# A change to a kernel

A Trainium2 kernel in Tile. Each change is traced through the code before it is run; then its result is given, and at the end why.

## The inputs

From the reference program:

~~~python
D_MODEL = 1024
BATCH = 1
SEQ = 512
DEPTH = 1
EPS = 1e-6
CONV_WIDTH = D_MODEL
CONV_K = 3
GDN_HEADS = 8
GDN_DK = 128
GDN_DV = 128
GDN_CONV_K = 4
GDN_CHUNK = 64
GDN_QK = GDN_HEADS * GDN_DK
GDN_VW = GDN_HEADS * GDN_DV
D_FF = 256 * ((8 * D_MODEL // 3 + 255) // 256)
FFN_CONV_K = 3
IN_SPLITS = (CONV_WIDTH, CONV_WIDTH, CONV_WIDTH, GDN_QK, GDN_QK, GDN_VW, GDN_VW, GDN_HEADS, GDN_HEADS, D_MODEL, D_MODEL)
IN_WIDTH = sum(IN_SPLITS)
kernel_name = "hybrid_shortconv_gdn_gated_merge_convffn"
_drawn_inputs = setup_inputs
def setup_inputs(seed: int = 0) -> dict:
    key = jax.random.key(seed)
    ks = jax.random.split(key, 16)
    f32 = jnp.float32
    nrm = lambda k, shape, scale: jax.random.normal(k, shape, f32) * scale
    x = jax.random.normal(ks[0], (BATCH, SEQ, D_MODEL), f32)
    norm_mix_g = 1.0 + nrm(ks[1], (DEPTH, D_MODEL), 0.02)
    w_in = nrm(ks[2], (DEPTH, D_MODEL, IN_WIDTH), D_MODEL ** -0.5)
    conv_a_w = nrm(ks[3], (DEPTH, CONV_K, CONV_WIDTH), CONV_K ** -0.5)
    gdn_conv_w = nrm(ks[4], (DEPTH, GDN_CONV_K, 2 * GDN_QK + GDN_VW), GDN_CONV_K ** -0.5)
    gdn_A_log = jnp.log(jax.random.uniform(ks[5], (DEPTH, GDN_HEADS), f32, 1.0, 16.0))
    dt = jnp.exp(jax.random.uniform(ks[6], (DEPTH, GDN_HEADS), f32, np.log(1e-3), np.log(1e-1)))
    gdn_dt_bias = dt + jnp.log(-jnp.expm1(-dt))
    gdn_norm_g = 1.0 + nrm(ks[7], (DEPTH, GDN_DV), 0.02)
    w_a_out = nrm(ks[8], (DEPTH, CONV_WIDTH, D_MODEL), CONV_WIDTH ** -0.5)
    w_b_out = nrm(ks[9], (DEPTH, GDN_VW, D_MODEL), GDN_VW ** -0.5)
    w_o = nrm(ks[10], (DEPTH, D_MODEL, D_MODEL), D_MODEL ** -0.5)
    norm_ffn_g = 1.0 + nrm(ks[11], (DEPTH, D_MODEL), 0.02)
    w_up = nrm(ks[12], (DEPTH, D_MODEL, 2 * D_FF), D_MODEL ** -0.5)
    ffn_conv_w = nrm(ks[13], (DEPTH, FFN_CONV_K, 2 * D_FF), FFN_CONV_K ** -0.5)
    w_down = nrm(ks[14], (DEPTH, D_FF, D_MODEL), D_FF ** -0.5)
    norm_final_g = 1.0 + nrm(ks[15], (D_MODEL,), 0.02)
    return {"x": x, "norm_mix_g": norm_mix_g, "w_in": w_in, "conv_a_w": conv_a_w,
            "gdn_conv_w": gdn_conv_w, "gdn_A_log": gdn_A_log, "gdn_dt_bias": gdn_dt_bias,
            "gdn_norm_g": gdn_norm_g, "w_a_out": w_a_out, "w_b_out": w_b_out, "w_o": w_o,
            "norm_ffn_g": norm_ffn_g, "w_up": w_up, "ffn_conv_w": ffn_conv_w, "w_down": w_down,
            "norm_final_g": norm_final_g}
def setup_inputs(seed=0):
    import zlib
    import numpy as np
    out = dict(_drawn_inputs(seed))
    spreads = {}
    factors = {'gdn_norm_g': 8.0, 'norm_ffn_g': 4.185, 'norm_final_g': 2.856}
    for name, (base, spread) in spreads.items():
        noise = np.random.default_rng([zlib.crc32(name.encode()), seed]).standard_normal(out[name].shape)
        drawn = base * np.exp(spread * noise) if base else spread * noise
        out[name] = __import__('jax').numpy.asarray(drawn.astype(out[name].dtype))
    for name, factor in factors.items():
        out[name] = (out[name] * factor).astype(out[name].dtype)
    return out
~~~

## The kernel

This version passes the check below. Parts that the changes do not touch are left out, as marked.

~~~python
from collections import deque
from contextlib import ExitStack
import concourse.bass as bass
import concourse.tile as tile
from concourse import mybir
from concourse.masks import make_identity
from concourse._compat import with_exitstack
F32 = mybir.dt.float32
F32R = mybir.dt.float32r
AF = mybir.ActivationFunctionType
ALU = mybir.AluOpType
PSUM = bass.MemoryType.PSUM
DRAM = bass.MemoryType.DRAM
P = 128
S = 512
NT = S // P
D = 1024
ND = D // P
H = 8
DFF = 2816
NF = DFF // P
NA = NF - ND
EPS = 1e-6
C_BG, C_CG, C_XV, C_Q, C_K, C_V, C_Z, C_GA, C_GB = range(0, 36, 4)
GW = 256
Y_V, Y_T, Y_G, Y_N, Y_E, SLAB = 4, 17, 16, 3, 4, 4
Y_F = (5,4,4,2)
WARM = 3
WQ = 11
class Task:
    def __init__(self, gen):
        self.gen, self.done, self.mark = gen, False, 0
    def step(self):
        if not self.done:
            got = next(self.gen, self)
            if got is self:
                self.done = True
            elif got is not None:
                self.mark = got
    def until(self, mark):
        while not self.done and self.mark < mark:
            self.step()
    def finish(self):
        while not self.done:
            self.step()
@with_exitstack
def layer_kernel(ctx, tc, x, norm_mix_g, w_in, w_ab, conv_a_w, gdn_conv_w, gdn_A_log, gdn_dt_bias,
                 gdn_norm_g, w_a_out, w_b_out, w_o, norm_ffn_g, w_up, ffn_conv_w, w_down,
                 norm_final_g, out):
    nc = tc.nc
    pe, act, dve, pool = nc.tensor, nc.scalar, nc.vector, nc.gpsimd
    x2 = x[0]
    out2 = out[0]
    ps = ctx.enter_context(tc.tile_pool(name="ps", bufs=8, space=PSUM))
    dram = ctx.enter_context(tc.tile_pool(name="dram", bufs=1, space=DRAM))
    const = ctx.enter_context(tc.tile_pool(name="const", bufs=1))
    wp = ctx.enter_context(tc.tile_pool(name="wp", bufs=2))
    cnt = [0]
    def nm(s):
        cnt[0] += 1
        return f"{s}{cnt[0]}"
    def bank():
        return ps.tile([P, 512], F32, tag="ps", name=nm("ps"))
    chains, mids, backs, evacs, splits, sums_of = (deque() for _ in range(6))
    nmm = [0]
    def advance(queue, n):
        while n and queue:
            queue[0].step()
            if queue[0].done:
                queue.popleft()
            else:
                n -= 1
    def tick():
        advance(backs, 1)
        advance(mids, 1)
        advance(chains, 1)
        advance(evacs, 2)
        advance(splits, 1)
        advance(sums_of, 1)
    def drain(queue):
        while queue:
            advance(queue, 1)
    def mm(o, a, b, start, stop, free=False):
        pe.matmul(o, lhsT=a, rhs=b, start=start, stop=stop, skip_group_check=free)
        nmm[0] += o.shape[-1]
        if nmm[0] >= SLAB * S:
            nmm[0] -= SLAB * S
            tick()
    KO = (0, 2, 4, 6, 1, 3, 5, 7)
    def mm3(o, pairs, first=True, free=False):
        n = len(pairs)
        for i, (ah, al, bh, bl) in enumerate(pairs):
            mm(o, ah, bl, first and i == 0, False, free)
            mm(o, al, bh, False, False, free)
        for i, (ah, al, bh, bl) in enumerate(pairs):
            mm(o, ah, bh, False, i == n - 1, free)
    class Block:
        def __init__(self, src, quarter=(4, P)):
            self.src, self.quarter = src, quarter
            self.raw, self.ready = None, False
            self.wh, self.wl = {}, {}
        def load(self):
            if self.raw is not None:
                return
            self.raw = wp.tile([P, 4, *self.quarter], F32, tag="raw", bufs=2, name=nm("raw"))
            nc.sync.dma_start(out=self.raw, in_=self.src())
        def part(self, name, src):
            wh = self.wh[name] = wp.tile([P, *self.quarter], F32R, tag="wh", bufs=WQ, name=nm("wh"))
            wl = self.wl[name] = wp.tile([P, *self.quarter], F32R, tag="wl", bufs=WQ, name=nm("wl"))
            act.copy(out=wh, in_=src)
            dve.tensor_tensor(out=wl, in0=src, in1=wh.bitcast(F32), op=ALU.subtract)
        def split(self):
            if self.ready:
                return
            self.ready = True
            for q in range(4):
                self.part(q, self.raw[:, q])
                yield
    class SumBlock(Block):
        def split(self):
# ... lines 121 to 124 left out
            def to(q, a, b, op):
                dve.tensor_tensor(out=r[q], in0=a, in1=b, op=op)
# ... lines 127 to 144 left out
            yield
    def run_jobs(jobs):
        jobs[1][0].load()
        for i, (block, use) in enumerate(jobs):
            Task(block.split()).finish()
            drain(splits)
            if i + 1 < len(jobs):
                splits.append(Task(jobs[i + 1][0].split()))
            if i + 2 < len(jobs):
                jobs[i + 2][0].load()
            use(block.wh, block.wl)
    def piece(w, j, k):
        hk = k // (ND // 2)
        return w[(0, 1)[hk] if j == 0 else (3, 2)[hk]][:, k % (ND // 2)]
    def products(o, wh, wl, j, x_, lo=0, hi=S, order=KO):
        mm3(o[:, lo:hi], [(piece(wh, j, k), piece(wl, j, k), x_[0][:, k, lo:hi], x_[1][:, k, lo:hi])
                          for k in order])
    def col_job(w, i, xs, consume, pre=None):
        def use(wh, wl):
            if pre:
                pre()
            x_ = xs() if callable(xs) else xs
            for j in range(GW // P):
                o = bank()
                products(o, wh, wl, j, x_)
                evacs.append(Task(consume(j, o)))
        return Block(lambda: w[i]), use
# ... lines 172 to 178 left out
        def to(i, dst, a, c):
            dve.tensor_tensor(out=dst, in0=a, in1=c, op=ALU.subtract)
            yield
            act.copy(out=ts[0][:, i], in_=dst)
            dve.tensor_tensor(out=ts[1][:, i], in0=dst, in1=ts[0][:, i].bitcast(F32), op=ALU.subtract)
            yield
            yield
# ... lines 186 to 189 left out
    def sum_job(w, i, xs, sums, consume, place, pre=None):
        def use(wh, wl):
            if pre:
                pre()
            drain(sums_of)
            x_, ts = xs() if callable(xs) else xs, sums()
            A, B, C = bank(), bank(), bank()
            L, R = slice(0, HS), slice(HS, S)
            dst = place()
            u, v = scratch("u"), scratch("v")
            def times(o, form, b, first):
                mm3(o, [(wh[form][:, k], wl[form][:, k], b[0][:, k], b[1][:, k]) for k in range(ND // 2)],
                    first, not first)
            def quarter(K, T):
                return [x_[e][:, K * 4:K * 4 + 4, T * HS:T * HS + HS] for e in range(2)]
            def t(i_):
                return [ts[e][:, i_] for e in range(2)]
            def s12():
                act.copy(out=u[:, L], in_=A[:, L])
                dve.tensor_tensor(out=u[:, R], in0=A[:, R], in1=u[:, L], op=ALU.add)
                yield
            def s43():
                dve.tensor_tensor(out=v.rearrange("p (t c) -> p t c", t=2),
                                  in0=B.rearrange("p (t c) -> p t c", t=2),
                                  in1=u[:, R].unsqueeze(1).broadcast_to([P, 2, HS]), op=ALU.add)
                yield
            def outs():
                dve.tensor_tensor(out=dst[:, HS:HS + S], in0=C, in1=v, op=ALU.add)
                yield
                dve.tensor_tensor(out=dst[:, HS + S:], in0=B[:, L], in1=v[:, R], op=ALU.add)
                yield
            def last():
                act.copy(out=dst[:, L], in_=A[:, L])
                yield
                for j in range(2):
                    yield from consume(j, dst[:, j * S:(j + 1) * S])
# ... lines 226 to 240 left out
    def split(dst, idx, src):
        act.copy(out=dst[0][:, idx], in_=src)
        dve.tensor_tensor(out=dst[1][:, idx], in0=src, in1=dst[0][:, idx].bitcast(F32), op=ALU.subtract)
    def conv(dst, src, wcol, taps):
        act.activation(out=dst, in_=src, func=AF.Copy, scale=wcol(taps - 1))
        for j in range(taps - 2, -1, -1):
            sh = taps - 1 - j
            dve.scalar_tensor_tensor(out=dst[:, sh:], in0=src[:, :S - sh], scalar=wcol(j),
                                     in1=dst[:, sh:], op0=ALU.mult, op1=ALU.add)
            yield
    ident = const.tile([P, P], F32, name="ident")
    make_identity(nc, ident)
    nhalf = const.tile([P, 8], F32, name="nhalf")
    pool.memset(nhalf, -0.5)
    phalf = const.tile([P, 8], F32, name="phalf")
    pool.memset(phalf, 0.5)
    wA = const.tile([P, P], F32, name="wA")
    wF = const.tile([P, 133], F32, name="wF")
    room = {}
    def scratch(tag):
        return room["pool"].tile([P, S], F32, tag=tag, bufs=2, name=nm(tag))
    def pair_out():
        return room["pool"].tile([P, 2 * S], F32, tag="o", bufs=room.get("o", 3), name=nm("o"))
    p1 = ExitStack()
    hp = p1.enter_context(tc.tile_pool(name="hp", bufs=1))
    hT = [hp.tile([P, ND, S], F32R, tag=f"h{i}", name=f"hT{i}") for i in range(2)]
    yb = hp.tile([P, ND, S], F32, name="yb")
    p2 = ExitStack()
    gs = p2.enter_context(tc.tile_pool(name="gs", bufs=1))
    small = lambda n: gs.tile([P, 32], F32, name=n)
    beta, negG, neG, eG, kdv, eGl = (small(n) for n in ("beta", "negG", "neG", "eG", "kdv", "eGl"))
    gtd = dram.tile([32, P], F32, name="gtd")
    ucd = [dram.tile([4, 8, 32, 32], F32, name=f"ucd{p}") for p in range(4)]
    tbd = [dram.tile([4, 8, 32, 32], F32, name=f"tbd{p}") for p in range(4)]
    k_block = Block(lambda: w_in[C_K])
    HS = S // 2
    def ab_products(o, lo, hi):
        for i in (0, 1):
            for k in KO:
                mm(o[0:32, lo:hi], ab2[:, k, :], hT[i][:, k, lo:hi], i == 0 and k == KO[0],
                   i == 1 and k == KO[-1])
    def ab_split():
        raw = ab_raw
        act.copy(out=ab2[:, :, 0:16], in_=raw)
        dve.tensor_tensor(out=ab2[:, :, 16:32], in0=raw, in1=ab2[:, :, 0:16].bitcast(F32), op=ALU.subtract)
    TTf = gs.tile([P, 8, P], F32, name="TTf")
    T64 = gs.tile([64, 8, 64], F32, name="T64")
    triu = gs.tile([P, P], F32, name="triu")
    ones = gs.tile([P, P], F32, name="ones")
    full = gs.tile([P, P], F32, name="mfull")
    mask16 = gs.tile([P, 32], F32, name="mask16")
    nlow = gs.tile([64, 16, 16], F32, name="nlow")
# ... lines 293 to 314 left out
    with tc.tile_pool(name="st1", bufs=1) as st1:
        rt = st1.tile([P, NT], F32, name="rt")
        ab2 = gs.tile([P, ND, 32], F32R, name="ab2")
        warm = st1.tile([P, S], F32, name="warm")
        dve.memset(warm, 0.0)
        act.activation(out=rt[:, 0:1], in_=nhalf[:, 0:1], func=AF.Exp)
        xts = []
        halves = [slice(0, D), slice(0, D // 2), slice(D // 2, D)]
        def load_x(t):
            xt = st1.tile([P, D], F32, tag="xt", bufs=4, name=nm("xt"))
            for sl in halves[:1] if t > 1 else halves[1:]:
                nc.sync.dma_start(out=xt[:, sl], in_=x2[t * P:(t + 1) * P, sl])
            xts.append(xt)
        load_x(0)
        load_x(1)
        wr = st1.tile([P, P], F32, name="wr")
# ... lines 331 to 333 left out
        ab_raw = st1.tile([P, ND, 16], F32, name="ab_raw")
# ... lines 335 to 338 left out
        dtb = gs.tile([P, H], F32, name="dtb")
        nc.sync.dma_start(out=dtb, in_=gdn_dt_bias[0].partition_broadcast(P))
        alg = gs.tile([P, H], F32, name="alg")
        nc.sync.dma_start(out=alg, in_=gdn_A_log[0].partition_broadcast(P))
        fr = ffn_conv_w.rearrange("o j (c p) -> (o j c) p", p=P)
        wr2 = st1.tile([66, P], F32, name="wr2")
        nc.sync.dma_start(out=wr2, in_=fr[0:66])
        wr3 = st1.tile([67, P], F32, name="wr3")
# ... lines 347 to 352 left out
        sst = st1.tile([P, 2 * NT], F32, name="sst")
        xrs = {}
        def norm_x(t):
            sq = st1.tile([P, D], F32, tag="sq", bufs=2, name=nm("sq"))
            parts = halves[:1] if t > 1 else halves[1:]
            for i, sl in enumerate(parts):
                acc = sst[:, 2 * t + i:2 * t + i + 1]
                act.activation(out=sq[:, sl], in_=xts[t][:, sl], func=AF.Square, accum_out=acc)
                if i:
                    dve.scalar_tensor_tensor(out=rt[:, t:t + 1], in0=acc, scalar=1.0 / D, in1=rt[:, t:t + 1],
                                             op0=ALU.mult, op1=ALU.add)
                else:
                    dve.tensor_scalar(rt[:, t:t + 1], acc, 1.0 / D, EPS, op0=ALU.mult, op1=ALU.add)
            pool.tensor_tensor(out=rt[:, t:t + 1], in0=rt[:, t:t + 1], in1=nhalf[:, 0:1], op=ALU.pow)
        def scale_x(t):
            xr = xrs[t] = st1.tile([P, D], F32, tag="xr", bufs=2, name=nm("xr"))
            for sl in halves[:1] if t > 1 else halves[1:]:
                dve.tensor_scalar(xr[:, sl], xts[t][:, sl], rt[:, t:t + 1], None, op0=ALU.mult)
        def turn_x(t, bs):
            for k in range(ND):
                c = (k % 2) * HS + (t % 2) * P
                pe.transpose(out=bs[k // 2][:, c:c + P], in_=xrs[t][:, k * P:(k + 1) * P], identity=ident)
        def out_x(lo, bs):
            for ks in ((0, 2, 4, 6), (1, 3, 5, 7)):
                for lw in range(2):
                    for k in ks:
                        g = wA[:, 120 + k:121 + k]
                        src = bs[k // 2][:, (k % 2) * HS:(k % 2 + 1) * HS]
                        hh = hT[0][:, k, lo:lo + HS]
                        if lw == 0:
                            act.activation(out=hh, in_=src, func=AF.Copy, scale=g)
                        else:
                            dve.scalar_tensor_tensor(out=hT[1][:, k, lo:lo + HS], in0=src, scalar=g,
                                                     in1=hh.bitcast(F32), op0=ALU.mult, op1=ALU.subtract)
        bs = [bank() for _ in range(ND // 2)]
        with tc.manual_schedule(engines={mybir.EngineType.DVE, mybir.EngineType.Activation, mybir.EngineType.Pool}):
            pe.transpose(out=po[:, 0:P], in_=wr, identity=ident)
            norm_x(0)
# ... lines 391 to 423 left out
    gd = p2.enter_context(tc.tile_pool(name="gd", bufs=1))
    def hn(ap):
        return ap.rearrange("p (h n) -> p h n", n=NT)
    def prep(pr):
        Dm = gd.tile([P, 8, P], F32, tag="Dm", name=nm("Dm"))
        nc.sync.dma_start(out=Dm, in_=gtd[8 * pr:8 * pr + 8, :].partition_broadcast(P))
        pool.affine_select(out=Dm, in_=Dm, compare_op=ALU.is_ge, fill=-1e30, base=0,
                           pattern=[[0, 8], [1, P]], channel_multiplier=-1)
        Dms[pr] = Dm
    def exps(pr):
        Dm = Dms[pr]
        for f in range(8):
            tc.keep_in_program_order(
                act.activation(out=Dm[:, f, :], in_=Dm[:, f, :], func=AF.Exp,
                               bias=negG[:, 8 * pr + f:8 * pr + f + 1]))
    Dms = {}
    def gates_chain(o):
        abT = gd.tile([P, S], F32, tag="cv", bufs=3, name="abT")[0:32]
# ... lines 442 to 447 left out
        abv = gd.tile([P, 16, NT], F32, name="abv")
        dve.tensor_copy(out=abv, in_=ab4[:, 16:32])
        dve.tensor_tensor(out=abv, in0=abv, in1=ab4[:, 0:16], op=ALU.add)
        T = lambda n: gd.tile([P, 32], F32, tag=n, name=nm(n))
        u, t, z, q, g = T("u"), T("t"), T("z"), T("q"), T("g")
        dve.tensor_tensor(out=hn(u), in0=abv[:, 0:8, :], in1=dtb.unsqueeze(2).broadcast_to([P, H, NT]), op=ALU.add)
        tc.keep_in_program_order(act.activation(out=hn(beta), in_=abv[:, 8:16, :], func=AF.Exp, scale=-1.0))
        tc.keep_in_program_order(act.activation(out=alg, in_=alg, func=AF.Exp))
        dve.tensor_scalar(t, u, -1.0, None, op0=ALU.mult)
        dve.tensor_tensor(out=t, in0=t, in1=u, op=ALU.min)
        tc.keep_in_program_order(act.activation(out=t, in_=t, func=AF.Exp))
        yield
        pool.tensor_scalar(beta, beta, 1.0, None, op0=ALU.add)
# ... lines 461 to 486 left out
        dve.tensor_tensor(out=kdv, in0=Gl, in1=G, op=ALU.subtract)
        act.activation(out=kdv, in_=kdv, func=AF.Exp)
        act.activation(out=eGl, in_=Gl, func=AF.Exp)
        act.activation(out=eG, in_=G, func=AF.Exp)
        dve.tensor_scalar(neG, eG, -1.0, None, op0=ALU.mult)
        yield
        o4 = bank()
        pe.transpose(out=o4[0:32, 0:P], in_=G, identity=ident)
        GT = gd.tile([32, P], F32, name="GT")
# ... lines 496 to 498 left out
    def use_ab():
        ab_products(o_ab, HS, S)
        chains.append(Task(gates_chain(o_ab)))
    def bc(ap, n):
        return ap.unsqueeze(2).broadcast_to([P, ap.shape[1], n])
    def flat(ap):
        return ap.rearrange("p f c -> p (f c)")
    VREAD, SCANNED = 1, 2
    def tl(n, b=1, shape=(P, 8, P)):
        return gd.tile(list(shape), F32, tag=n, bufs=b, name=nm(n))
    def turn(src):
        o = bank()
        for n in range(NT):
            pe.transpose(out=o[:, n * P:(n + 1) * P], in_=src[:, n * P:(n + 1) * P], identity=ident)
        return o, o.rearrange("p (n d) -> p n d", d=P)
    def front(pr, st):
# ... lines 515 to 519 left out
        Dm = Dms.pop(pr)
        ssk = tl("ssk", 2, (P, 8))
        kn = tl("kn", 2)
        junk = tl("junk", 1, (P, P))
        ap_, sk = tl("ap", 2, (P, 8)), tl("sk", 2, (P, 8))
        U, A = tl("U", 2), tl("A", 2)
        for h in range(2):
            o, ov = turn(kq[:, h, 0, :])
            yield
            for n in range(NT):
                act.activation(out=junk, in_=ov[:, n, :], func=AF.Square, accum_out=ssk[:, 4 * h + n:4 * h + n + 1])
            dve.tensor_tensor(out=kn[:, 4 * h:4 * h + 4], in0=ov,
                              in1=bc(kdv[:, c0 + 4 * h:c0 + 4 * h + 4], P), op=ALU.mult)
# ... lines 533 to 552 left out
        UB = tl("UB", 1, (64, 16, 16))
        TB = tl("TB", 1, (64, 16, 16))
        half = lambda d, e: d.rearrange("q f (e r) (g c) -> e g (q f) r c", e=2, g=2)[e, e]
        um = tl("um", 2, (P, 8, 32))
        for q in range(4):
            sl = slice(32 * q, 32 * q + 32)
# ... lines 559 to 567 left out
        yield
        vs, ssq = tl("vs", 2), tl("ssq", 2, (P, 8))
        for h in range(2):
            o, ov = turn(kq[:, h, 1, :])
            yield
            for n in range(NT):
                act.activation(out=junk, in_=ov[:, n, :], func=AF.Square, accum_out=ssq[:, 4 * h + n:4 * h + n + 1])
        for _ in range(Y_V):
            yield
# ... lines 577 to 584 left out
        dve.memset(TB.rearrange("p i j -> p (i j)")[:, ::17], 1.0)
        sub = tl("sub", 1, (64, 64))
        for j in range(1, 15):
            m = 15 - j
# ... lines 589 to 597 left out
            nc.sync.dma_start(out=half(tbd[pr], e), in_=TB[32 * e:32 * e + 32])
        if pr:
            mtask[pr - 1].finish()
        T = tl("T", 2, (P, 8, 32))
        for q in range(4):
            nc.sync.dma_start(out=T[32 * q:32 * q + 32], in_=tbd[pr][q].rearrange("f r c -> r f c"))
        mtask[pr] = Task(mid(pr, U, um, T, (pr, st, kn, A, ap_, vs, ssq)))
        mids.append(mtask[pr])
    def mid(pr, U, um, T, rest):
        for _ in range(Y_T):
            yield
        TT = tl("TT", 2, (P, 8, 32))
        dve.transpose(out=flat(TT), in_=flat(T))
        yield
        yield
        o = bank()
        for f in range(8):
            for q in range(4):
                sl = slice(32 * q, 32 * q + 32)
                pe.matmul(o[sl, 32 * f:32 * f + 32], lhsT=um[sl, f, :], rhs=T[sl, f, :], start=True, stop=True)
        Y = tl("Y", 2, (P, 8, 32))
        act.copy(out=flat(Y), in_=o[:, 0:256])
        yield
        yield
        o = bank()
        for f in range(8):
            for q in range(4):
                sl = slice(32 * q, 32 * q + 32)
                pe.matmul(o[sl, 32 * f:32 * f + 32], lhsT=TT[sl, f, :], rhs=Y[sl, f, :], start=True, stop=True)
        T2 = tl("T", 2, (P, 8, 32))
        dve.tensor_tensor(out=flat(T2), in0=flat(T), in1=o[:, 0:256], op=ALU.subtract)
        T = T2
        TT = tl("TT", 2, (P, 8, 32))
        dve.transpose(out=flat(TT), in_=flat(T))
        reach(pr - 1, SCANNED)
        for q in range(4):
            sl = slice(32 * q, 32 * q + 32)
            if q < 2:
                act.copy(out=T64[sl, :, sl], in_=T[sl])
        for q in (2, 3, 0, 1):
            sl = slice(32 * q, 32 * q + 32)
            pool.tensor_copy(out=TTf[sl, :, sl], in_=TT[sl])
        yield
        yield
        s0, s1 = slice(0, 32), slice(32, 64)
        qa = [slice(64 * b, 64 * b + 32) for b in range(2)]
        qb = [slice(64 * b + 32, 64 * b + 64) for b in range(2)]
        o = bank()
        for f in range(8):
            for b in range(2):
                pe.matmul(o[qb[b], 32 * f:32 * f + 32], lhsT=U[qa[b], f, qb[b]], rhs=T[qa[b], f, :],
                          start=True, stop=True)
        Y = tl("Y", 2, (P, 8, 32))
        for b in range(2):
            act.copy(out=flat(Y[qb[b]]), in_=o[qb[b], 0:256])
        yield
        yield
        o1, o2 = bank(), bank()
        for f in range(8):
            fs = slice(32 * f, 32 * f + 32)
            for b in range(2):
                pe.matmul(o1[qa[b], fs], lhsT=Y[qb[b], f, :], rhs=TT[qb[b], f, :], start=True, stop=True)
        for f in range(8):
            fs = slice(32 * f, 32 * f + 32)
            pe.matmul(o2[s1, fs], lhsT=TT[s1, f, :], rhs=Y[s1, f, :], start=True, stop=True)
        v32 = lambda a: a.rearrange("p (f c) -> p f c", c=32)
        act.activation(out=T64[s1, :, s0], in_=v32(o2[s1, 0:256]), func=AF.Copy, scale=-1.0)
        for b in (1, 0):
            act.activation(out=TTf[qa[b], :, qb[b]], in_=v32(o1[qa[b], 0:256]), func=AF.Copy, scale=-1.0)
        yield
        yield
        Y64 = tl("Y64", 1, (P, 8, 64))
        lo, hi = slice(0, 64), slice(64, 128)
        o = bank()
        for f in range(8):
            pe.matmul(o[hi, 64 * f:64 * f + 64], lhsT=U[lo, f, hi], rhs=T64[:, f, :], start=True, stop=True)
        act.copy(out=flat(Y64[hi]), in_=o[hi, :])
        yield
        yield
        o1 = bank()
        for f in range(8):
            pe.matmul(o1[lo, 64 * f:64 * f + 64], lhsT=Y64[hi, f, :], rhs=TTf[hi, f, hi], start=True, stop=True)
        act.activation(out=TTf[lo, :, hi], in_=o1[lo, :].rearrange("p (f c) -> p f c", c=64),
                       func=AF.Copy, scale=-1.0)
        ctask[pr] = Task(back(*rest))
        backs.append(ctask[pr])
    def back(pr, st, kn, A, ap_, vs, ssq):
        kq = st["kq"]
        c0 = 8 * pr
        col = lambda a, f: a[:, c0 + f:c0 + f + 1]
        junk = tl("junk", 1, (P, P))
        on = vs
        sso = tl("sso", 2, (P, 8))
        St = [None, None]
        for n in range(NT):
            sl = slice(n * P, (n + 1) * P)
            rs = []
            for h in range(2):
                f = h * 4 + n
                if n == 0:
                    rs.append(vs[:, f, :])
                    continue
                o = bank()
                pe.matmul(o[:, 0:P], lhsT=kq[:, h, 0, sl], rhs=St[h], start=True, stop=True)
                pe.matmul(o[:, P:2 * P], lhsT=kq[:, h, 1, sl], rhs=St[h], start=True, stop=True)
                r = tl("r", 4, (P, P))
                dve.scalar_tensor_tensor(out=r, in0=o[:, 0:P], scalar=col(neG, f), in1=vs[:, f, :],
                                         op0=ALU.mult, op1=ALU.add)
                act.activation(out=on[:, f, :], in_=o[:, P:2 * P], func=AF.Copy, scale=col(eG, f))
                rs.append(r)
            if n:
                yield
            vns = []
            for h in range(2):
                f = h * 4 + n
                o = bank()
                pe.matmul(o[:, 0:P], lhsT=TTf[:, f, :], rhs=rs[h], start=True, stop=True)
                vn = tl("vn", 4, (P, P))
                dve.tensor_scalar(vn, o[:, 0:P], ap_[:, f:f + 1], None, op0=ALU.mult)
                vns.append(vn)
            yield
            if n < NT - 1:
                for h in range(2):
                    f = h * 4 + n
                    o2 = bank()
                    pe.matmul(o2[:, 0:P], lhsT=kn[:, f, :], rhs=vns[h], start=True, stop=True)
                    S2 = tl("S", 4, (P, P))
                    if n == 0:
                        dve.tensor_copy(out=S2, in_=o2[:, 0:P])
                    else:
                        dve.scalar_tensor_tensor(out=S2, in0=St[h], scalar=col(eGl, f), in1=o2[:, 0:P],
                                                 op0=ALU.mult, op1=ALU.add)
                    St[h] = S2
            for h in range(2):
                f = h * 4 + n
                o = bank()
                pe.matmul(o[:, 0:P], lhsT=A[:, f, :], rhs=vns[h], start=True, stop=True)
                if n == 0:
                    act.copy(out=on[:, f, :], in_=o[:, 0:P])
                else:
                    dve.tensor_tensor(out=on[:, f, :], in0=on[:, f, :], in1=o[:, 0:P], op=ALU.add)
                act.activation(out=junk, in_=on[:, f, :], func=AF.Square, accum_out=sso[:, f:f + 1])
            yield
        yield SCANNED
        fac = tl("fac", 2, (P, 8))
        dve.tensor_scalar(ssq, ssq, EPS, EPS * P, op0=ALU.add, op1=ALU.mult)
        dve.scalar_tensor_tensor(out=fac, in0=sso, scalar=1.0 / P, in1=ssq, op0=ALU.mult, op1=ALU.add)
        pool.tensor_tensor(out=fac, in0=fac, in1=nhalf, op=ALU.pow)
        for _ in range(Y_N):
            yield
        while "z" not in st:
            yield
        for h in range(2):
            for n in range(NT):
                f = h * 4 + n
                dve.tensor_scalar(on[:, f, :], on[:, f, :], fac[:, f:f + 1], None, op0=ALU.mult)
            yield
            yield
            o, ov = turn(on[:, 4 * h:4 * h + 4].rearrange("p n d -> p (n d)"))
            yo = yb[:, 2 * pr + h, :]
            dve.scalar_tensor_tensor(out=yo, in0=o, scalar=ng, in1=yo, op0=ALU.mult, op1=ALU.mult)
    ctask, ftask, mtask = {}, {}, {}
    def reach(p, mark):
        if p < 0:
            return
        if p not in ctask:
            ftask[p].finish()
            mtask[p].finish()
        for e in range(p):
            ctask[e].finish()
        ctask[p].until(mark)
    def pair_jobs(pr):
        st = {}
        def qkv(which, j, o):
            c = gd.tile([P, S], F32, tag="cv", bufs=3, name=nm("cv"))
            yield from conv(c, o, gdn_w(which * 8 + 2 * pr + j), 4)
            if which == 1 and j == 0:
                reach(pr - 2, 99)
                st["kq"] = gd.tile([P, 2, 2, S], F32, tag="kq", bufs=2, name=nm("kq"))
                st["kqs"] = hp.tile([P, 2, 2, 2, S], F32R, tag="s", name=nm("kqs"))
            if which == 2 and j == 0:
                if pr:
                    ftask[pr - 1].until(VREAD)
                st["vT"] = gd.tile([P, 2, S], F32, tag="vT", name=nm("vT"))
            dst = (lambda: st["kq"][:, j, 1, :], lambda: st["kq"][:, j, 0, :], lambda: st["vT"][:, j, :])[which]()
            act.activation(out=dst, in_=c, func=AF.Silu)
            yield
            if which < 2:
                hi, lo = (st["kqs"][:, i, j, 1 - which, :] for i in range(2))
                act.copy(out=hi, in_=dst)
                dve.tensor_tensor(out=lo, in0=dst, in1=hi.bitcast(F32), op=ALU.subtract)
                yield
            if which == 2 and j == 1:
                st["v"] = True
            if which == 0 and j == 1:
                ftask[pr] = Task(front(pr, st))
                chains.append(ftask[pr])
        def zc(j, o):
            act.activation(out=yb[:, 2 * pr + j, :], in_=o, func=AF.Silu)
            if j == 1:
                st["z"] = True
            yield
        def first_k(wh, wl):
            use_ab()
            for j in range(2):
                products(o_k[j], wh, wl, j, hT, HS, S)
                evacs.append(Task(qkv(1, j, o_k[j])))
        return [(k_block, first_k) if pr == 0 else col_job(w_in, C_K + pr, hT, lambda j, o: qkv(1, j, o)),
                col_job(w_in, C_Q + pr, hT, lambda j, o: qkv(0, j, o)),
                col_job(w_in, C_V + pr, hT, lambda j, o: qkv(2, j, o)),
                col_job(w_in, C_Z + pr, hT, zc)]
    jobs = []
    for p in range(4):
        jobs += pair_jobs(p)
    jobs.insert(14, jobs.pop(11))
    sgb = []
    def gb_use(g):
        def c(j, o):
            if not sgb:
                sgb.append(hp.tile([P, ND, S], F32, tag="s", name="sgb"))
            act.activation(out=sgb[0][:, 2 * g + j, :], in_=o, func=AF.Sigmoid)
            yield
        return c
    for g in range(4):
        jobs.append(col_job(w_in, C_GB + g, hT, gb_use(g)))
    p3 = ExitStack()
    st = {}
    held = {}
    def open_conv():
        drain(evacs)
        drain(chains)
        drain(mids)
        drain(backs)
        p2.close()
        sc = st["sc"] = p3.enter_context(tc.tile_pool(name="sc", bufs=1, side="right"))
        st["ts"] = [sc.tile([P, 4, 4, HS], F32R, tag=f"t{i}", name=f"ts{i}") for i in range(2)]
        st["ya"] = sc.tile([P, ND, S], F32, name="ya")
        room["pool"] = sc
        sums_of.append(Task(activation_sums(hT, st["ts"], sc.tile([P, ND, S], F32, tag="mixa", name="xf"))))
    def open_mix():
        st["mixa"] = st["sc"].tile([P, ND, S], F32, tag="mixa", name="mixa")
    def tmp(tag, bufs=2):
        return st["sc"].tile([P, S], F32, tag=tag, bufs=bufs, name=nm(tag))
    def cg_c(g):
        def c(j, o):
            if j == 0:
                held[g] = pair_out()
            act.copy(out=held[g][:, j * S:(j + 1) * S], in_=o)
            yield
        return c
    def cg_place(g):
        def p():
            held[g] = pair_out()
            return held[g]
        return p
    def nothing(j, o):
        return
        yield
    def xv_c(g):
        def c(j, o):
            m = 2 * g + j
            u = held[g][:, j * S:(j + 1) * S]
            dve.tensor_tensor(out=u, in0=o, in1=u, op=ALU.mult)
            c_ = tmp("c", 4)
            yield from conv(c_, u, ca_w(m), 3)
            held["c", m] = c_
        return c
    def bg_c(g):
        def c(j, o):
            m = 2 * g + j
            dve.tensor_tensor(out=st["ya"][:, m, :], in0=o, in1=held.pop(("c", m)), op=ALU.mult)
            yield
        return c
    hsums = lambda: st["ts"]
    for g in range(4):
        if g == 0:
            jobs += [col_job(w_in, C_CG + g, hT, cg_c(g), open_conv),
                     col_job(w_in, C_XV + g, hT, xv_c(g)),
                     col_job(w_in, C_BG + g, hT, bg_c(g))]
        else:
            jobs += [sum_job(w_in, C_CG + g, hT, hsums, nothing, cg_place(g)),
                     sum_job(w_in, C_XV + g, hT, hsums, xv_c(g), pair_out) if g == 3 else
                     col_job(w_in, C_XV + g, hT, xv_c(g)),
                     sum_job(w_in, C_BG + g, hT, hsums, bg_c(g), pair_out)]
    def ga_c(g):
        def c(j, o):
            act.activation(out=st["mixa"][:, 2 * g + j, :], in_=o, func=AF.Sigmoid)
            yield
        return c
    def ga_place(g):
        return lambda: st["mixa"][:, 2 * g:2 * g + 2, :].rearrange("p k n -> p (k n)")
    def wa_c(g):
        def c(j, o):
            m = 2 * g + j
            dve.tensor_tensor(out=st["mixa"][:, m, :], in0=o, in1=st["mixa"][:, m, :], op=ALU.mult)
            yield
        return c
    def split_ya():
        st["yas"] = [st["sc"].tile([P, ND, S], F32R, tag=f"t{i}", name=f"yas{i}") for i in range(2)]
        for k in range(ND):
            split(st["yas"], k, st["ya"][:, k, :])
            yield
    def split_yb():
        st["yb"] = [hp.tile([P, ND, S], F32R, tag=f"h{i}", name=f"yb{i}") for i in range(2)]
        for k in range(ND):
            split(st["yb"], k, yb[:, k, :])
            yield
    def start_split_ya():
        drain(evacs)
        splits.append(Task(split_ya()))
    def start_split_yb():
        drain(splits)
        drain(evacs)
        evacs.append(Task(split_yb()))
    for g in range(4):
        if g < 3:
            jobs.append(sum_job(w_in, C_GA + g, hT, hsums, ga_c(g), ga_place(g), open_mix if g == 0 else None))
        else:
            jobs.append(col_job(w_in, C_GA + g, hT, ga_c(g), start_split_ya))
    for g in range(4):
        jobs.append(col_job(w_a_out, g, lambda: st["yas"], wa_c(g), start_split_yb if g == 0 else None))
    def wb_c(g):
        def c(j, o):
            m = 2 * g + j
            if m == 0:
                st["mix"] = [st["sc"].tile([P, ND, S], F32R, tag=f"t{i}", name=f"mix{i}") for i in range(2)]
            t = tmp("t")
            dve.tensor_tensor(out=t, in0=o, in1=sgb[0][:, m, :], op=ALU.mult)
            dve.tensor_tensor(out=t, in0=t, in1=st["mixa"][:, m, :], op=ALU.add)
            yield
            split(st["mix"], m, t)
            yield
        return c
    for g in range(4):
        jobs.append(col_job(w_b_out, g, lambda: st["yb"], wb_c(g), (lambda: drain(evacs)) if g == 0 else None))
    def row_jobs(w, nk, xs, finish, pre, early, each=None):
        ng_ = nk // 2
        acc = []
        ws = {}
        def part(g, t):
            ts_ = slice(t * P, (t + 1) * P)
            x_ = xs(g)
            wh, wl = ws[g]
            for hf in range(2):
                for kk in range(2):
                    k = 2 * g + kk
                    xh, xl = x_[0][:, kk, ts_], x_[1][:, kk, ts_]
                    q = 2 * kk + hf
                    mm(acc[t][hf], xl, wh[q], k == 0, False)
                    mm(acc[t][hf], xh, wl[q], False, False)
                    mm(acc[t][hf], xh, wh[q], False, k == nk - 1)
        def use(g, wh, wl):
            ws[g] = (wh, wl)
            if g == 0:
                pre()
                acc.extend([bank() for _ in range(2)] for _ in range(NT))
            if each and g < ng_ - 1:
                each(g)
            if g < ng_ - 2:
                for t in range(NT):
                    part(g, t)
            elif g == ng_ - 2:
                if early:
                    part(g, NT - 1)
                part(g, 0)
            else:
                for t in range(NT):
                    if 0 < t and not (early and t == NT - 1):
                        part(g - 1, t)
                    part(g, t)
                    finish(t, acc[t])
        return [(Block(lambda g=g: w[g].rearrange("p k (h n) -> p (k h) n", h=2), (512,)), (lambda wh, wl, g=g: use(g, wh, wl))) for g in range(ng_)]
    p7 = ExitStack()
    fins = []
    def open_o():
        drain(evacs)
        p1.close()
        fp = ctx.enter_context(tc.tile_pool(name="fp", bufs=1))
        st["x1"] = fp.tile([P, NT, D], F32, name="x1")
        st["h2"] = [fp.tile([P, ND, S], F32R, name=f"h2{i}") for i in range(2)]
        s7 = st["s7"] = p7.enter_context(tc.tile_pool(name="s7", bufs=2))
        gff = st["gff"] = s7.tile([P, D], F32, name="gff", bufs=1)
        nc.sync.dma_start(out=gff, in_=norm_ffn_g[0].partition_broadcast(P))
        for t in range(NT):
            nc.sync.dma_start(out=st["x1"][:, t, :], in_=x2[t * P:(t + 1) * P, :])
    def fin1(t, acc):
        s7, x1, h2 = st["s7"], st["x1"], st["h2"]
        ss = s7.tile([P, 2], F32, tag="ss", name=nm("ss"))
        hn_ = s7.tile([P, D], F32, tag="hn", name=nm("hn"))
        for hf in range(2):
            sl = slice(hf * 512, (hf + 1) * 512)
            dve.tensor_tensor(out=x1[:, t, sl], in0=x1[:, t, sl], in1=acc[hf], op=ALU.add)
            act.activation(out=hn_[:, sl], in_=x1[:, t, sl], func=AF.Square, accum_out=ss[:, hf:hf + 1])
        r = s7.tile([P, 1], F32, tag="r", name=nm("r"))
        dve.tensor_tensor(out=r, in0=ss[:, 0:1], in1=ss[:, 1:2], op=ALU.add)
# ... lines 993 to 1012 left out
        fins.append(Task(later()))
        chains.append(fins[-1])
    jobs += row_jobs(w_o, ND, lambda g: [e[:, 2 * g:2 * g + 2] for e in st["mix"]], fin1, open_o, True)
    gates = {}
    def open_up():
        p7.close()
        p3.close()
        up = st["up"] = ctx.enter_context(tc.tile_pool(name="up", bufs=1, side="right"))
        cvp = st["cvp"] = ctx.enter_context(tc.tile_pool(name="cvp", bufs=2))
        room["pool"], room["o"] = cvp, 2
        st["ts"] = [up.tile([P, 4, 4, HS], F32R, tag=f"t{i}", name=f"us{i}") for i in range(2)]
        st["aT"] = [up.tile([P, NA, S], F32, name="aTa")]
        xf = up.tile([P, ND, S], F32, tag="late", name="xf2")
        st["gfn"] = cvp.tile([P, D], F32, name="gfn", bufs=1)
        nc.sync.dma_start(out=st["gfn"], in_=norm_final_g.partition_broadcast(P))
        return xf
    def ffn(m):
        if m < NA:
            return st["aT"][0][:, m, :]
        if len(st["aT"]) == 1:
            st["aT"].append(st["up"].tile([P, NF - NA, S], F32, tag="late", name="aTb"))
        return st["aT"][1][:, m - NA, :]
    def split_ffn(k):
        if "as" not in st:
            st["as"] = [st["up"].tile([P, 8, S], F32R, tag=f"t{i}", name=f"as{i}") for i in range(2)]
        split(st["as"], k % 8, ffn(k))
    def gate_c(g):
        def c(j, o):
            m = 2 * g + j
            t = st["cvp"].tile([P, S], F32, tag="g", bufs=4, name=nm("g"))
            yield from conv(t, o, ff_w(m), 3)
            act.activation(out=t, in_=t, func=AF.Silu)
            gates[m] = t
            yield
        return c
    def val_c(g):
        def c(j, o):
            m = 2 * g + j
            t = st["cvp"].tile([P, S], F32, tag="v", bufs=2, name=nm("v"))
            yield from conv(t, o, ff_w(NF + m), 3)
            dve.tensor_tensor(out=ffn(m), in0=t, in1=gates.pop(m), op=ALU.mult)
            yield
        return c
    first = []
    def first_gate(wh, wl):
        first.append((wh, wl))
    def first_val(wh, wl):
        first.append((wh, wl))
        h2 = st["h2"]
        os_ = [[bank(), bank()], [bank(), bank()]]
        for lo in (0, HS):
            for f in fins[lo // P:lo // P + 2]:
                f.finish()
            if lo:
                xf = open_up()
            for i, (wh, wl) in enumerate(first):
                for j in range(2):
                    products(os_[i][j], wh, wl, j, h2, lo, lo + HS, range(ND))
                    if lo:
                        evacs.append(Task((gate_c, val_c)[i](0)(j, os_[i][j])))
        sums_of.append(Task(activation_sums(h2, st["ts"], xf)))
    for g in range(NF // 2):
        def up_job(i, c, plain):
            if plain:
                return col_job(w_up, i, lambda: st["h2"], c)
            return sum_job(w_up, i, lambda: st["h2"], hsums, c, pair_out)
        gj = up_job(g, gate_c(g), g < 2 or g == NF // 2 - 1)
        vj = up_job(NF // 2 + g, val_c(g), True)
        jobs += [(gj[0], first_gate), (vj[0], first_val)] if g == 0 else [gj, vj]
    def fin2(t, acc):
        cvp, x1 = st["cvp"], st["x1"]
        ss = cvp.tile([P, 2], F32, tag="ss", name=nm("ss"))
        y = pair_out()
        r = cvp.tile([P, 1], F32, tag="r", name=nm("r"))
        halves = [slice(hf * 512, (hf + 1) * 512) for hf in range(2)]
        for hf, sl in enumerate(halves):
            dve.tensor_tensor(out=x1[:, t, sl], in0=x1[:, t, sl], in1=acc[hf], op=ALU.add)
            act.activation(out=acc[hf], in_=x1[:, t, sl], func=AF.Square, accum_out=ss[:, hf:hf + 1])
            dve.tensor_tensor(out=y[:, sl], in0=x1[:, t, sl], in1=st["gfn"][:, sl], op=ALU.mult)
            if hf == 0:
                dve.tensor_scalar(r, ss[:, 0:1], 1.0 / D, EPS, op0=ALU.mult, op1=ALU.add)
        dve.scalar_tensor_tensor(out=r, in0=ss[:, 1:2], scalar=1.0 / D, in1=r, op0=ALU.mult, op1=ALU.add)
        pool.tensor_tensor(out=r, in0=r, in1=nhalf[:, 0:1], op=ALU.pow)
        dve.tensor_scalar(y[:, halves[0]], y[:, halves[0]], r, None, op0=ALU.mult)
        act.activation(out=y[:, halves[1]], in_=y[:, halves[1]], func=AF.Copy, scale=r)
        for sl in halves:
            nc.sync.dma_start(out=out2[t * P:(t + 1) * P, sl], in_=y[:, sl])
    def ahead(g):
        for kk in range(2):
            split_ffn(2 * g + kk)
            yield
    def open_down():
        drain(evacs)
        Task(ahead(0)).finish()
    def down_x(g):
        return [e[:, 2 * g % 8:2 * g % 8 + 2] for e in st["as"]]
    jobs += row_jobs(w_down, NF, down_x, fin2, open_down, False, lambda g: splits.append(Task(ahead(g + 1))))
    run_jobs(jobs)
    drain(chains)
_INS = ['x', 'norm_mix_g', 'w_in', 'w_ab', 'conv_a_w', 'gdn_conv_w', 'gdn_A_log', 'gdn_dt_bias', 'gdn_norm_g',
        'w_a_out', 'w_b_out', 'w_o', 'norm_ffn_g', 'w_up', 'ffn_conv_w', 'w_down', 'norm_final_g']
_OUTS = [((1, 512, 1024), 'float32')]
def laid_out(inputs):
    import numpy as np
    def cols(w):
        b = w.reshape(ND, P, -1, 2, P).transpose(2, 1, 3, 0, 4)
        b = np.concatenate([b[:, :, 0], np.roll(b[:, :, 1], ND // 2, axis=2)], axis=2)
        return np.ascontiguousarray(b.reshape(-1, P, 2 * ND, P))
    def rows(w):
        return np.ascontiguousarray(w.reshape(-1, 2, P, D).transpose(0, 2, 1, 3))
    a = {k: np.asarray(v) for k, v in inputs.items()}
    w = a["w_in"][0]
    a["w_in"] = cols(np.concatenate([w[:, :7168], w[:, 7184:]], axis=1))
    a["w_ab"] = np.ascontiguousarray(w[:, 7168:7184].reshape(ND, P, 16).transpose(1, 0, 2))
    for n in ("w_a_out", "w_b_out", "w_up"):
        a[n] = cols(a[n][0])
    for n in ("w_o", "w_down"):
        a[n] = rows(a[n][0])
    return a
def kernel(**inputs):
    import numpy as _np
    import concourse.bacc as _bacc
    import concourse.tile as _tile
    from concourse import mybir as _mybir
    from concourse.bass_utils import run_bass_kernel_spmd as _run
    inputs = laid_out(inputs)
    nc = _bacc.Bacc("TRN2", target_bir_lowering=False, num_devices=1, dynamic_dma_scratch_size=1024)
    arrays, args = {}, []
    for name in _INS:
        a = _np.ascontiguousarray(inputs[name])
        arrays[f"in_{name}_dram"] = a
        args.append(nc.dram_tensor(f"in_{name}_dram", a.shape, _mybir.dt.from_np(a.dtype), kind="ExternalInput").ap())
    for i, (shape, dtype) in enumerate(_OUTS):
        dt = _mybir.dt.from_np(_np.dtype(dtype))
        args.append(nc.dram_tensor(f"out_{i}_dram", shape, dt, kind="ExternalOutput").ap())
    with _tile.TileContext(nc) as tc:
        layer_kernel(tc, *args)
    r = _run(nc, [arrays], core_ids=[0])
    got = tuple(r.results[0][f"out_{i}_dram"] for i in range(len(_OUTS)))
    return got[0]
~~~

## The check

Each version is built for the chip and then run in the instruction-level simulator with its race detector on. The run must end, and the outputs must be finite and agree with the reference within bounds. A version can fail by a data race, a semaphore race, a deadlock, NaN or inf, wrong values, a read of memory that it has not written, or a refusal by the build. The simulator fills memory that was never written with NaN and refuses most reads of bytes that still belong to an earlier tile. Tile gives a tile its slot at its first write; tiles of one tag take their slots in the order in which the code first writes them, while other ready work may be reordered; a deadlock over slots is found when the kernel is built.

## Change 1, to the kernel above

~~~diff
--- before.py
+++ after.py
@@ -26,7 +26,7 @@
 Y_V, Y_T, Y_G, Y_N, Y_E, SLAB = 4, 17, 16, 3, 4, 4
 Y_F = (5,4,4,2)
 WARM = 3
-WQ = 11
+WQ = 12
 class Task:
     def __init__(self, gen):
         self.gen, self.done, self.mark = gen, False, 0
@@ -685,7 +685,6 @@
         kq = st["kq"]
         c0 = 8 * pr
         col = lambda a, f: a[:, c0 + f:c0 + f + 1]
-        junk = tl("junk", 1, (P, P))
         on = vs
         sso = tl("sso", 2, (P, 8))
         St = [None, None]
@@ -736,7 +735,7 @@
                     act.copy(out=on[:, f, :], in_=o[:, 0:P])
                 else:
                     dve.tensor_tensor(out=on[:, f, :], in0=on[:, f, :], in1=o[:, 0:P], op=ALU.add)
-                act.activation(out=junk, in_=on[:, f, :], func=AF.Square, accum_out=sso[:, f:f + 1])
+                act.activation(out=o[:, P:2 * P], in_=on[:, f, :], func=AF.Square, accum_out=sso[:, f:f + 1])
             yield
         yield SCANNED
         fac = tl("fac", 2, (P, 8))
@@ -858,7 +857,7 @@
             m = 2 * g + j
             u = held[g][:, j * S:(j + 1) * S]
             dve.tensor_tensor(out=u, in0=o, in1=u, op=ALU.mult)
-            c_ = tmp("c", 4)
+            c_ = tmp("c", 2)
             yield from conv(c_, u, ca_w(m), 3)
             held["c", m] = c_
         return c
@@ -1107,8 +1106,9 @@
     def down_x(g):
         return [e[:, 2 * g % 8:2 * g % 8 + 2] for e in st["as"]]
     jobs += row_jobs(w_down, NF, down_x, fin2, open_down, False, lambda g: splits.append(Task(ahead(g + 1))))
-    run_jobs(jobs)
-    drain(chains)
+    with tc.manual_schedule(engines={mybir.EngineType.DVE, mybir.EngineType.Activation}):
+        run_jobs(jobs)
+        drain(chains)
 _INS = ['x', 'norm_mix_g', 'w_in', 'w_ab', 'conv_a_w', 'gdn_conv_w', 'gdn_A_log', 'gdn_dt_bias', 'gdn_norm_g',
         'w_a_out', 'w_b_out', 'w_o', 'norm_ffn_g', 'w_up', 'ffn_conv_w', 'w_down', 'norm_final_g']
 _OUTS = [((1, 512, 1024), 'float32')]
~~~

### Trace

1. Hunks in order.
   - `WQ = 12`: tags `wh` and `wl` in pool `wp` gain one slot each of 4·128·4 = 2048 bytes per partition.
   - `back` loses its `junk` tile. The Square output goes to `o[:, P:2 * P]`, columns 128..255 of the bank in use.
   - `tmp("c", 2)`: tag `c` in pool `sc` drops from 4 slots to 2.
   - `run_jobs` and `drain(chains)` run under `tc.manual_schedule` for DVE and Activation.

2. Space while `gd` is open, in bytes per partition.
   - `const`: 512+32+32+512+544 = 1632.
   - `wp`: raw 16384, plus 2·12·2048 = 49152, gives 65536.
   - `hp`: 32768+16384+16384 = 65536.
   - `gs`: 768+4096+2048+1536+128+1024+1024+64 = 10688.
   - `gd`: Dm 4096, cv 6144, abv/T/GT 1408, kn 8192, U and A 16384, vs 8192, kq 16384, vT 4096, UB/TB 2048, um 2048, T/TT/Y 6144, Y64 2048, r/vn/S 6144, junk 512, sub 256, small ones 384. Together 84480.
   - Sum 227872. Against about 228,200 (a little under 229376−1024), about 300 remain. Tiles in left-out parts of `gates_chain` and `front` are not visible; two [P, 32] tiles would still fit. `front` keeps `junk`, so its removal from `back` saves nothing.

3. Space while `sc` is open: ts 32768, ya 16384, mixa 16384, u/v/c/t 4·4096 and o 12288 make 94208. With 1632+65536+65536 that is 226912, under about 228,200. With four `c` slots it would be 231008, so this cut pays for `WQ`. The `up` stage is 222944. These close.

4. Are two `c` slots enough? `xv_c(0)` creates c for m=0 and m=1, and `bg_c(0)` pops both. `advance` steps only `queue[0]` of `evacs`, so XV of g+1 starts only after both BG tasks of g. At g=1, m=2 takes the slot of m=0, whose last reader `held.pop(("c", m))` is already traced. For g=3 the XV job is a sum job whose `last` consumes j=0 then j=1; its queueing lines are left out. The live count stays at 2.

5. Square into PSUM. At n=0 the bank holds only `o[:, 0:P]`; columns P..2P are write-only here, so nothing unwritten is read. The output is F32, four bytes, which ScalarE may write. Can ScalarE hit the bank while DVE reads it? At n=1, n=2 and n=3 the activation reads `on[:, f, :]`, which `dve.tensor_tensor` writes from `o[:, 0:P]`; that dependency orders the pair. At n=0 `act.copy` reads the bank on ScalarE itself. ScalarE writes leave `has_written` alone and the bank's next user begins with `start=True`. `sso` is unchanged.

6. Does a fixed order on DVE and ScalarE close a cycle? That needs a slot whose old reader is traced after the new write. Column job: 24 matmuls of 512 give 6 ticks per bank at one tick per 2048 columns, and `evacs` gets 2 steps per tick, so conv's reads of `o` are traced within about two ticks, well inside 8 banks. `turn` banks are read at most one step later. `row_jobs` takes all 8 banks, with `finish(t, ...)` tracing the reads in order.

7. Weight slots. A sum job is about 21504 columns, 10.5 ticks. If it holds seven forms, two adjacent sum blocks want 14 slots of 12. The next block's splits advance one step per tick, so its sixth form comes near tick 6, after several products have been traced. The split step count and form order are left out. Twelve slots demand less than eleven.

8. Pair tiles. `kq`: `reach(pr - 2, 99)` traces the old readers first. `vT`: `ftask[pr - 1].until(VREAD)`. `TTf` and `T64`: `reach(pr - 1, SCANNED)`. `T`: `mtask[pr - 1].finish()`. `S`, `r` and `vn` need four live at most. `kqs` (tag `s`, one slot) has no such guard. For pair 3 the moved Z job leaves only V2 between Q2 and K3, about 17 ticks from front(2)'s start to the new write. The reads of `kqs` in `front` are left out, so this stays open though ample ticks exist.

9. Pools opened inside the context, and `keep_in_program_order` inside it, are calls whose combination the Trainium skill does not describe. No printed line contradicts them.

10. Weighing: no certain fault follows. The riskiest new access is the Square into the live bank, closed by `in_=on[:, f, :]`, written from that bank's read. Remaining risks are a slot cycle through `kqs` or the weight forms under fixed order, then the few hundred spare bytes. The forecast is a pass.

Verdict before the run: it passes the check (chance of passing: 66 in 100).

### Result

The version passed the check. It also gave the right result on a Trainium2 chip.

## Why change 1 passed

A near version deadlocked:

~~~text
DeadlockException: Deadlock detected!
Tile wh1125_6749 (needed by I-6751, InstTensorCopy from kernel.py::110) is waiting for a slot of tag 'wh' of pool 'wp' (bufs=11); all of that tag's slots are held by wh1079_6507, wh1081_6515, wh1083_6523, wh1088_6543, wh1104_6669, wh1106_6673, wh1108_6677, wh1110_6681, wh1117_6699, wh1119_6711, wh1122_6730.
Tile raw1132_6956 (needed by I-6957, InstDMACopy from kernel.py::106) is waiting for a slot of tag 'raw' of pool 'wp' (bufs=2); all of that tag's slots are held by raw1103_6667, raw1112_6685.
If the tiles on a line above must be live at the same time, raise bufs= for their tag or give some of them another tag.
[cut]
~~~

From that version to this one:

~~~diff
--- before.py
+++ after.py
@@ -27,5 +27,5 @@
 Y_F = (5,4,4,2)
 WARM = 3
-WQ = 11
+WQ = 12
 class Task:
     def __init__(self, gen):
@@ -686,5 +686,4 @@
         c0 = 8 * pr
         col = lambda a, f: a[:, c0 + f:c0 + f + 1]
-        junk = tl("junkb", 1, (P, P))
         on = vs
         sso = tl("sso", 2, (P, 8))
@@ -737,5 +736,5 @@
                 else:
                     dve.tensor_tensor(out=on[:, f, :], in0=on[:, f, :], in1=o[:, 0:P], op=ALU.add)
-                act.activation(out=junk, in_=on[:, f, :], func=AF.Square, accum_out=sso[:, f:f + 1])
+                act.activation(out=o[:, P:2 * P], in_=on[:, f, :], func=AF.Square, accum_out=sso[:, f:f + 1])
             yield
         yield SCANNED
@@ -859,5 +858,5 @@
             u = held[g][:, j * S:(j + 1) * S]
             dve.tensor_tensor(out=u, in0=o, in1=u, op=ALU.mult)
-            c_ = tmp("c", 4)
+            c_ = tmp("c", 2)
             yield from conv(c_, u, ca_w(m), 3)
             held["c", m] = c_
~~~

The tightest place is `first_gate` and `first_val`. `first_gate` only stores its weights, so they stay live until `first_val` reads them. While `first_val` runs, ticks also split the next gate block. Three blocks of four parts need 12 `wh` slots.

The near version had 11. Its message lists 4+4+3 holders: wh1079 to wh1088, wh1104 to wh1110, wh1117 to wh1122. The fourth part, wh1125, waits. The four names between raw1112 and wh1117 fit the four banks of `os_`. The phase is thus likely, not named.

That copy is traced in the low half. The gate weights are read again in the `lo = HS` half, after `f.finish()`, whose later ScalarE and DVE work (partly left out) likely fills `h2`. With those engines held to program order, it queues behind the waiting copy. The rule comes from the message and the code: a slot wait must not stand ahead of work that its release needs. `WQ = 12` removes the wait. The passing kernel had 11 slots, but its main schedule was not fixed, so other ready work could pass the copy.

The other hunks free room. Two fewer `c` slots return 4096 bytes, and dropping `junkb` returns 512. By the printed tiles, keeping `junkb` with 12 slots gives 228384 against about 228,200 (not run). The Square into `o[:, P:2 * P]` waits for the DVE read through `on`, or follows `act.copy` on ScalarE.

The trace in hindsight. The outcome was right, but the place where the near version broke was not examined. Steps 3 to 5 soundly closed space, `c` slots and the PSUM write.

Step 6 checked banks only and passed over `first_val`. Step 7 is false in "Twelve slots demand less than eleven": the slots are supply, and the demand at `first_val` is 4+4+4 = 12, so 12 is an exact fit and 11 is one short. Its own pair of sum blocks rested on left-out split lines.

The pass settles the narrow space of step 2, the `kqs` doubt of step 8 and the pools opened inside `manual_schedule` of step 9, for this build. The near version's slot fault is absent here.

To carry over. When an engine's order is fixed over a kernel that splits weights ahead, count the live parts at every job that only stores its weights for a later one, and compare that count with `bufs`. Then add up the bytes that the extra slots cost in each phase.
